# A change to a kernel

A Trainium2 kernel in Tile. Each change is traced through the code before it is run; then its result is given, and at the end why.

## The inputs

From the reference program:

~~~python
D_MODEL = 2048
BATCH = 1
SEQ = 256
DEPTH = 1
N_MIXERS = 4
GROUP_WIDTH = D_MODEL // N_MIXERS
GDN_HEADS = 4
GDN_HEAD_DIM = GROUP_WIDTH // GDN_HEADS
MLSTM_HEADS = 4
MLSTM_HEAD_DIM = GROUP_WIDTH // MLSTM_HEADS
RGLRU_BLOCKS = 4
RGLRU_BLOCK_DIM = GROUP_WIDTH // RGLRU_BLOCKS
RGLRU_C = 8.0
RWKV_HEAD_DIM = 64
RWKV_HEADS = GROUP_WIDTH // RWKV_HEAD_DIM
RWKV_DECAY_LORA = 64
RWKV_A_LORA = 64
RWKV_GATE_LORA = 128
CONV_WIDTH = 4
CHUNK = 64
FFN_HIDDEN = -(-8 * D_MODEL // (3 * 256)) * 256
NORM_EPS = 1e-6
RWKV_LN_EPS = 64e-5
GDN_COLS = 4 * GROUP_WIDTH + 2 * GDN_HEADS
MLSTM_COLS = 4 * GROUP_WIDTH + 2 * MLSTM_HEADS
RGLRU_COLS = 2 * GROUP_WIDTH
RWKV_COLS = 3 * GROUP_WIDTH + RWKV_DECAY_LORA + RWKV_A_LORA + RWKV_GATE_LORA
IN_COLS = GDN_COLS + MLSTM_COLS + RGLRU_COLS + RWKV_COLS
MIXER_SPLITS = [GDN_COLS, GDN_COLS + MLSTM_COLS, GDN_COLS + MLSTM_COLS + RGLRU_COLS]
kernel_name = 'hybrid_parallel_heads_gdn_mlstm_rglru_rwkv7'
~~~

The reference program's inputs, by name, type and shape:

~~~text
x: float32 [1, 256, 2048]
attn_norm: float32 [1, 2048]
w_in: float32 [1, 2048, 6928]
gdn_conv: float32 [1, 4, 1536]
gdn_a_log: float32 [1, 4]
gdn_dt_bias: float32 [1, 4]
gdn_norm: float32 [1, 128]
mlstm_conv: float32 [1, 4, 1024]
mlstm_b_i: float32 [1, 4]
mlstm_b_f: float32 [1, 4]
mlstm_norm: float32 [1, 4, 128]
rglru_conv: float32 [1, 4, 512]
rglru_conv_b: float32 [1, 512]
rglru_w_a: float32 [1, 4, 128, 128]
rglru_b_a: float32 [1, 512]
rglru_w_x: float32 [1, 4, 128, 128]
rglru_b_x: float32 [1, 512]
rglru_lambda: float32 [1, 512]
rwkv_mu: float32 [1, 1792]
rwkv_w0: float32 [1, 512]
rwkv_w2: float32 [1, 64, 512]
rwkv_a0: float32 [1, 512]
rwkv_a2: float32 [1, 64, 512]
rwkv_g2: float32 [1, 128, 512]
rwkv_k_k: float32 [1, 512]
rwkv_k_a: float32 [1, 512]
rwkv_r_k: float32 [1, 8, 64]
rwkv_ln_w: float32 [1, 8, 64]
rwkv_ln_b: float32 [1, 8, 64]
w_out: float32 [1, 2048, 2048]
ffn_norm: float32 [1, 2048]
ffn_w_gate: float32 [1, 2048, 5632]
ffn_w_up: float32 [1, 2048, 5632]
ffn_w_down: float32 [1, 5632, 2048]
final_norm: float32 [2048]
~~~

## The kernel

This version passes the check below. Parts that the changes do not touch are left out, as marked.

~~~python
import math
from contextlib import ExitStack
import concourse.bass as bass
import concourse.tile as tile
from concourse import mybir
F32 = mybir.dt.float32
F32R = mybir.dt.float32r
AF = mybir.ActivationFunctionType
ALU = mybir.AluOpType
PSUM = bass.MemoryType.PSUM
P = 128
T = 256
D = 2048
W = 512
KT = D // P
HID = 5632
HT = HID // P
EPS = 1e-6
LN_EPS = 64e-5
OFF_GDN, OFF_ML, OFF_RG, OFF_RW = 0, 2056, 4112, 5136
CDEC = math.exp(-0.5)
TICKS = 0.65
LAG = 20
UNIT = 1024
PRIO = 20
EPRIO = 40
WARM = 14
TAIL = 3
HOLD = {("rw1", 17): 1, ("gates", 1): 1, ("rg0", 0): 1, ("rg1", 1): 3}
SLOTS = dict(A=14, B=13, L=4, D=16)
NRAW, NHI = 4, 3
RW, RG, GD, ML = OFF_RW, OFF_RG, OFF_GDN, OFF_ML
CHAN = (
    ("attn_norm", 16), ("ffn_norm", 16), ("rwkv_mu", 14), ("rwkv_w0", 4), ("rwkv_a0", 4), ("rwkv_k_k", 4), ("rwkv_k_a", 4), ("rwkv_r_k", 4),
    ("rwkv_ln_w", 4), ("rwkv_ln_b", 4), ("rglru_conv", 16), ("rglru_conv_b", 4), ("rglru_b_a", 4), ("rglru_b_x", 4), ("rglru_lambda", 4),
    ("gdn_norm", 1), ("mlstm_norm", 4), ("gdn_conv", 48), ("mlstm_conv", 32),
)
NCHAN = sum(n for _, n in CHAN)
def plan():
    units = []
    cols = [RW + c for c in range(0, 1792, 256)] + [RG + c for c in range(0, 1024, 256)] + [o + c for o in (GD, ML) for c in range(0, 2048, 256)]
    for c in cols:
        units += [("w_in", k, 4, c, 256) for k in range(0, KT, 4)]
    units += [("w_out", k, 2, c, 512) for c in range(0, D, 512) for k in range(0, KT, 2)]
    for c in range(0, HID, 512):
        units += [(w, k, 2, c, 512) for w in ("ffn_w_gate", "ffn_w_up") for k in range(0, KT, 2)]
    units += [("ffn_w_down", k, 1, c, 1024) for c in range(0, D, 1024) for k in range(HT)]
    return units
UNIT_AT = {u: i for i, u in enumerate(plan())}
def lay_out(inputs):
    import numpy as np
    A = {k: np.asarray(v) if k == "final_norm" else np.asarray(v)[0] for k, v in inputs.items()}
    r = {"x": A["x"], "final_norm": A["final_norm"]}
    r["xT"] = A["x"].T.reshape(KT, P, T).transpose(1, 0, 2)
    r["chan"] = np.concatenate([A[k].reshape(n, P) for k, n in CHAN]).T
    u = np.empty((len(UNIT_AT), P, UNIT), A["w_in"].dtype)
    for (w, k, nk, c, n), i in UNIT_AT.items():
        u[i] = A[w][k * P : (k + nk) * P, c : c + n].reshape(nk, P, n).transpose(1, 0, 2).reshape(P, UNIT)
    r["units"] = u
    g = np.concatenate([A["w_in"][:, o + 2048 : o + 2056] for o in (GD, ML)], axis=1)
    r["gate_w"] = g.reshape(KT, P, 16).transpose(1, 0, 2).reshape(P, 256)
    z = np.zeros(4, g.dtype)
    r["gate_b"] = np.stack([np.concatenate([A["gdn_dt_bias"], z, A["mlstm_b_i"], A["mlstm_b_f"]]), np.concatenate([A["gdn_a_log"], z, z, z])], axis=1)
    r["lora"] = np.concatenate([np.concatenate([A["rwkv_w2"], A["rwkv_a2"]]), A["rwkv_g2"]], axis=1)
    r["rglru"] = np.concatenate([A[k].transpose(1, 0, 2).reshape(P, 512) for k in ("rglru_w_a", "rglru_w_x")], axis=1)
    return {k: np.ascontiguousarray(v) for k, v in r.items()}
class Emitter:
    def __init__(self, ctx, tc, A, out, dbg=None, parts=("rw", "gd", "ml", "rg", "tail", "ffn")):
        self.tc, self.nc, self.A, self.out, self.dbg, self.parts = tc, tc.nc, A, out, dbg or {}, parts
        self.n = self.acc = self.nb = 0
        self.phase = 1
        self.chain = {}
        E = ctx.enter_context
        self.cp = E(tc.tile_pool(name="const", bufs=1))
        self.wp = E(tc.tile_pool(name="wts", bufs=1))
        self.xp = E(tc.tile_pool(name="xp", bufs=1))
        self.dp = E(tc.tile_pool(name="dr", bufs=1, space=bass.MemoryType.DRAM))
        self.pp = E(tc.tile_pool(name="ps", bufs=1, space=PSUM))
        self.gens = []
        self.mix = {}
        self.PT = {}
        self.pe = Lag(self)
    def nm(self, s):
        self.n += 1
        return f"{s}_{self.n}"
    def const(self, shape, name, dt=F32):
        return self.cp.tile(shape, dt, name=name, tag=name)
    def big(self):
        return self.pp.tile([P, 512], F32, name=self.nm("big"), tag="big", bufs=3)
    def mx(self):
        return self.pp.tile([P, 512], F32, name=self.nm("mx"), tag="mx", bufs=4)
    def mxl(self):
        return self.pp.tile([P, 512], F32, name=self.nm("mxl"), tag="mxl", bufs=1)
    def bank(self):
        if self.gens or self.phase == 1:
            return self.big()
        self.nb += 1
        return (self.big, self.mx, self.big, self.mx, self.big, self.mx, self.mxl, self.mx)[self.nb % 8]()
    def init_slots(self, pool, counts):
        self.spool = pool
        self.free_slots = {k: list(range(n)) for k, n in counts.items()}
        self.slot_of = {}
    def S(self, k=1, c="A"):
        key = c if k == 1 else "D"
        if not self.free_slots[key]:
            keys = [x for x in ("A", "B", "L", "D") if self.free_slots[x] and (k == 1 or x == "D")]
            if not keys:
                raise MemoryError(f"no slot for {key}")
            key = keys[0]
        q = self.free_slots[key]
        i = q.pop(0)
        w = 1024 if key == "D" else 512
        t = self.spool.tile([P, w], F32, name=self.nm(f"s{key}{i}"), tag=f"slot{key}{i}")
        if w != 512 * k:
            t = t[:, 0 : 512 * k]
        self.slot_of[id(t)] = (key, i, t)
        return t
    def free(self, *ts):
        for t in ts:
            key, i, _ = self.slot_of.pop(id(t))
            self.free_slots[key].append(i)
    def weights(self, *key):
        with self.tc.high_priority(offset=PRIO):
            return self.halves(self.raw(*key), *key)
    def raw(self, *key):
        raw = self.wp.tile([P, UNIT], F32, name=self.nm("raw"), tag="raw", bufs=NRAW)
        self.ch("sp", self.nc.sync.dma_start, raw, self.A["units"][UNIT_AT[key]])
        return raw
    def halves(self, raw, name, k, nk, c, n):
        nc = self.nc
        hi = self.wp.tile([P, nk, n], F32R, name=self.nm("whi"), tag="whi", bufs=NHI)
        lo = self.wp.tile([P, nk, n], F32R, name=self.nm("wlo"), tag="wlo", bufs=NHI)
        rv = raw.rearrange("p (k n) -> p k n", k=nk)
        self.ch("act", nc.scalar.activation, hi, rv, AF.Copy)
        self.ch("dve", nc.vector.tensor_tensor, lo, rv, hi.bitcast(F32), op=ALU.subtract)
        return hi, lo
    def mm3(self, out, ahi, alo, bhi, blo, start, stop):
        nc = self.nc
        i = nc.tensor.matmul(out, ahi, bhi, start=start, stop=False, skip_group_check=True)
        nc.tensor.matmul(out, ahi, blo, start=False, stop=False, skip_group_check=True)
        self.last_mm = nc.tensor.matmul(out, alo, bhi, start=False, stop=stop, skip_group_check=True)
        return i
    def behind(self):
        return self.tc.issue_after(self.last_mm.ins)
    def tick(self, k=1):
        self.acc += k
        while self.acc >= 1:
            self.acc -= 1
            for g in list(self.gens):
                name, gen, step, hold = g
                if hold:
# ... lines 152 to 155 left out
                except StopIteration:
                    self.gens.remove(g)
                g[2] += 1
                g[3] = HOLD.get((name, g[2]), 0)
    def spawn(self, name, g):
        self.gens.append([name, g, 0, HOLD.get((name, 0), 0)])
    def setup(self):
        nc, A = self.nc, self.A
# ... lines 164 to 166 left out
        for k, n in CHAN:
            self.PT[k] = self.pc[:, c : c + n]
            c += n
        ch = self.ch
        wu = self.const([P, 512], "wu", mybir.dt.bfloat16)
        ch("dve", nc.vector.memset, wu, 0.0)
        ch("act", nc.scalar.activation, self.const([P, 1], "wa"), wu[:, 0:1], AF.Square)
        z = self.mxl()
        for _ in range(WARM):
            ch("pe", nc.tensor.matmul, z, wu[:, 0:P], wu, start=True, stop=True)
        key = lambda g, c: ("w_in", 4 * c, 4, (RW + 1536, RW)[g], 256)
        raws, self.xt = {}, []
        def load(c):
            raws[0, c] = self.raw(*key(0, c))
            t = self.S(2)
            ch("sp", nc.sync.dma_start, t.rearrange("p (k t) -> p k t", k=4), A["xT"][:, 4 * c : 4 * c + 4, :])
            self.xt.append(t)
            raws[1, c] = self.raw(*key(1, c))
        load(0)
        load(1)
        self.nhi = self.xp.tile([P, KT, T], F32R, name="nhi", tag="nhi")
        self.nlo = self.xp.tile([P, KT, T], F32R, name="nlo", tag="nlo")
        self.UH = [(self.S(2), self.S(2)) for _ in range(4)]
        self.un = [tuple(t.bitcast(F32R)[:, (k % 4) * T : (k % 4) * T + T] for t in self.UH[k // 4]) for k in range(KT)]
        banks = [self.big(), self.big()]
        for c in range(4):
            ws = [self.halves(raws[0, c], *key(0, c))]
            for k in range(4 * c, 4 * c + 4):
                u, w = self.xt[c][:, (k % 4) * T : (k % 4) * T + T], self.PT["attn_norm"][:, k : k + 1]
                ch("act", nc.scalar.activation, self.un[k][0], u, AF.Copy, scale=w)
                ch("dve", nc.vector.scalar_tensor_tensor, self.un[k][1], u, w, self.un[k][0].bitcast(F32), op0=ALU.mult, op1=ALU.subtract)
            ws.append(self.halves(raws[1, c], *key(1, c)))
            for g, w in enumerate(ws):
                for l, r in ((0, 0), (0, 1), (1, 0)):
                    for m in range(2):
                        o = banks[g][:, m * T : m * T + T]
                        for kk in range(4):
                            k = 4 * c + kk
                            ch("pe", nc.tensor.matmul, o, w[l][:, kk, m * P : m * P + P], self.un[k][r], start=k == 0 and l == r == m == 0, stop=k == KT - 1 and l == 1, skip_group_check=True)
            if c < 2:
                load(c + 2)
        self.begun = self.chain
        self.chain = None
        self.ss = self.const([P, 2, 4], "ss")
        return banks
    def squares(self, c):
        nc = self.nc
        xs = self.S(2)
        nc.sync.dma_start(xs.rearrange("p (a n) -> p a n", a=2), self.A["x"].rearrange("(a p) d -> p a d", p=P)[:, :, c * 512 : c * 512 + 512])
        nc.scalar.activation(xs[:, 0:512], xs[:, 0:512], AF.Square, accum_out=self.ss[:, 0, c : c + 1])
        nc.vector.scalar_tensor_tensor(xs[:, 512:1024], xs[:, 512:1024], 1.0, xs[:, 512:1024], op0=ALU.mult, op1=ALU.mult, accum_out=self.ss[:, 1, c : c + 1])
        self.free(xs)
        if c == 3:
            self.rs0 = self.rstd(self.ss, "rs0")
    def scales(self, rs):
        nc = self.nc
        z = self.mx()
        for a in range(2):
            nc.tensor.matmul(z[:, a * P : a * P + P], rs[:, a : a + 1].to_broadcast([P, P]), self.ident, start=True, stop=True)
        self.R = self.S()
        nc.vector.tensor_copy(self.R[:, 0:T], z[:, 0:T])
    def ch(self, key, fn, *a, **k):
        last = self.chain.get(key) if self.chain is not None else None
        if last is None:
            i = fn(*a, **k)
        else:
            with self.tc.issue_after(last.ins):
                i = fn(*a, **k)
        if self.chain is not None:
            self.chain[key] = i
        return i
    def normalise(self, u):
        nc = self.nc
        hi, lo = self.nhi[:, 2 * u : 2 * u + 2, :], self.nlo[:, 2 * u : 2 * u + 2, :]
        f = self.xt[u // 2].rearrange("p (k t) -> p k t", k=4)[:, 2 * (u % 2) : 2 * (u % 2) + 2, :]
        for j in range(2):
            nc.vector.scalar_tensor_tensor(f[:, j, :], f[:, j, :], self.PT["attn_norm"][:, 2 * u + j : 2 * u + j + 1], self.R[:, 0:T], op0=ALU.mult, op1=ALU.mult)
        nc.scalar.activation(hi, f, AF.Copy)
        nc.gpsimd.tensor_tensor(lo, f, hi.bitcast(F32), op=ALU.subtract)
    def setup_consts(self):
        nc = self.nc
# ... lines 248 to 271 left out
        exact = self.const([P, 3, P], "exact", F32R)
        for i, t in enumerate((ones, bd, cent)):
            nc.scalar.activation(exact[:, i, :], t, AF.Copy)
        self.onesr, self.bdr, self.centr = (exact[:, i, :] for i in range(3))
        self.free(tmp)
# ... lines 277 to 280 left out
        cv = self.const([P, 8], "cv")
        for i, v in enumerate((1e-6, 4e-6, LN_EPS, -0.5 * math.log(128.0), 1.0)):
            nc.gpsimd.memset(cv[:, i : i + 1], v)
        self.c_eps, self.c_4eps, self.c_lneps, self.c_lnq, self.c_one = (cv[:, i : i + 1] for i in range(5))
    def setup_solver(self):
        nc = self.nc
        self.solver = [self.S(2) for _ in range(3)]
        blk, inv, self.tmp = self.solver
        nc.gpsimd.memset(inv, 0.0)
        nc.gpsimd.memset(inv[:, 0 : 1024 : 33], 1.0)
        self.blk, self.inv = (t.rearrange("p (a b) -> p a b", a=32) for t in (blk, inv))
    def setup_params(self):
        nc, A = self.nc, self.A
        self.lora_ = self.S(2)
        nc.sync.dma_start(self.lora_, A["lora"])
        self.lw, self.g2 = self.lora_[:, 0:512], self.lora_[:, 512:1024]
        hw = self.const([P, 22], "hw")
        nc.vector.tensor_scalar(hw[:, 0:14], self.PT["rwkv_mu"], -1.0, 1.0, op0=ALU.mult, op1=ALU.add)
        nc.vector.tensor_scalar(hw[:, 14:18], self.PT["rwkv_w0"], 0.5, None, op0=ALU.mult)
        nc.vector.tensor_scalar(hw[:, 18:22], self.PT["rwkv_a0"], 0.5, None, op0=ALU.mult)
        self.PT["mu1"], self.PT["w0h"], self.PT["a0h"] = hw[:, 0:14], hw[:, 14:18], hw[:, 18:22]
    def rstd(self, ss, name, ch=lambda key, fn, *a, **k: fn(*a, **k)):
        nc = self.nc
        m = ss.shape[1]
        s1 = self.const([P, m], name + "a")
        ch("dve", nc.vector.reduce_sum, s1, ss, axis=mybir.AxisListType.X)
        ch("dve", nc.vector.tensor_scalar, s1, s1, 1.0 / D, EPS, op0=ALU.mult, op1=ALU.add)
        r = self.const([P, m], name)
        nc.gpsimd.tensor_tensor(r, s1, self.mhalf[:, 0:m], op=ALU.pow)
        return r
    def transpose_in(self, src, wcol, kts):
        nc = self.nc
        kts = list(kts)
        for i in range(0, len(kts), 2):
            t = self.bank()
            for j in range(2):
                for a in range(2):
                    nc.tensor.transpose(t[:, j * T + a * P : j * T + a * P + P], src(a, kts[i + j]), self.ident)
            for j in range(2):
                k = kts[i + j]
                nc.scalar.activation(self.nhi[:, k, :], t[:, j * T : j * T + T], AF.Copy, scale=wcol[:, k : k + 1])
                nc.vector.scalar_tensor_tensor(self.nlo[:, k, :], t[:, j * T : j * T + T], wcol[:, k : k + 1], self.nhi[:, k, :].bitcast(F32), op0=ALU.mult, op1=ALU.subtract)
    def group(self, name, col, tm=False, acts=None, pre=None):
        bank = self.bank()
        acts = acts or [(self.nhi[:, k, :], self.nlo[:, k, :]) for k in range(KT)]
        first = None
        for u in range(4):
            w = self.weights(name, 4 * u, 4, col, 256)
            if pre:
                pre(u)
            for h in range(2):
                hs = slice(h * P, h * P + P)
                for kk in range(4):
                    k = 4 * u + kk
                    if tm:
                        a = (bank[:, h * T : h * T + T], acts[k][0][:, hs], acts[k][1][:, hs], w[0][:, kk, :], w[1][:, kk, :])
                    else:
                        a = (bank[:, h * T : h * T + T], w[0][:, kk, hs], w[1][:, kk, hs], *acts[k])
                    if k == 0 and h == 1:
                        with self.tc.issue_after(first.ins):
                            self.mm3(*a, start=False, stop=False)
                    else:
                        i = self.mm3(*a, start=k == 0, stop=k == KT - 1)
                        first = first or i
            self.tick(TICKS)
        return bank
class Lag:
    def __init__(self, em):
        self.em = em
    def matmul(self, *a, **k):
        with self.em.tc.high_priority(offset=-LAG):
            return self.em.nc.tensor.matmul(*a, **k)
    def transpose(self, *a, **k):
        with self.em.tc.high_priority(offset=-LAG):
            return self.em.nc.tensor.transpose(*a, **k)
def sums(em, mat, t, wait=0):
    nc = em.nc
    hi, lo = em.S(c="B"), em.S(c="B")
    h, l = hi.bitcast(F32R), lo.bitcast(F32R)
    nc.scalar.activation(h, t, AF.Copy)
    nc.gpsimd.tensor_tensor(l, t, hi, op=ALU.subtract)
    for _ in range(wait):
        yield
    z = em.mx()
    em.pe.matmul(z, mat, h, start=True, stop=False)
    em.pe.matmul(z, mat, l, start=False, stop=True)
    em.free(hi, lo)
    return z
class Seq:
    def __init__(self, em):
        self.em, self.last = em, None
    def mm(self, *a, **k):
        nc = self.em.nc
        if self.last is None:
            i = self.em.pe.matmul(*a, skip_group_check=True, **k)
        else:
            with self.em.tc.issue_after(self.last.ins):
                i = self.em.pe.matmul(*a, skip_group_check=True, **k)
        self.last = i
        return i
def evict(f):
    def g(em, *a, **k):
        with em.tc.high_priority(offset=EPRIO):
            return f(em, *a, **k)
    return g
@evict
def shift_mix(em, bank, tiles, R=None):
    nc = em.nc
    X = em.S()
    if R is not None:
        b = em.S()
        nc.vector.tensor_tensor(b.rearrange("p (j t) -> p j t", j=2), bank.rearrange("p (j t) -> p j t", j=2), R[:, 0:T].unsqueeze(1).to_broadcast([P, 2, T]), op=ALU.mult)
        bank = b
    mu, mu1 = em.PT["rwkv_mu"], em.PT["mu1"]
    for j, ti in enumerate(tiles):
        u, o = bank[:, j * T : j * T + T], X[:, j * T : j * T + T]
        nc.scalar.activation(o, u, AF.Copy, scale=mu1[:, ti : ti + 1])
        nc.vector.scalar_tensor_tensor(o[:, 1:T], u[:, 0 : T - 1], mu[:, ti : ti + 1], o[:, 1:T], op0=ALU.mult, op1=ALU.add)
    if R is not None:
        em.free(b)
    return X
def rwkv_lora(em, bank):
    nc = em.nc
    X = shift_mix(em, bank, (12, 13), em.R)
    nc.scalar.activation(X[0:64, 0:T], X[0:64, 0:T], AF.Tanh)
    nc.scalar.activation(X[:, T : 2 * T], X[:, T : 2 * T], AF.Tanh, scale=0.5)
    nc.vector.tensor_scalar(X[:, T : 2 * T], X[:, T : 2 * T], 0.5, 0.5, op0=ALU.mult, op1=ALU.add)
    return X
def rsqrt_ln(em, out, in_, bias, scale=1.0, ebias=0.0):
    nc = em.nc
    nc.scalar.activation(out, in_, AF.Ln, bias=bias, scale=scale)
    nc.scalar.activation(out, out, AF.Exp, scale=-0.5, bias=ebias)
def solve_blocks(em, q0, nq, steps, n=32):
    nc = em.nc
    blk, inv, tmp = em.blk[q0 : q0 + nq], em.inv[q0 : q0 + nq], em.tmp[q0 : q0 + nq]
    for j in range(n - 1):
        a, b = n - 1 - j, j + 1
        tv = tmp[:, 0 : a * b].rearrange("p (x y) -> p x y", x=a)
        col = blk[:, j, j + 1 : n].unsqueeze(2).to_broadcast([nq, a, b])
        row = inv[:, j, 0:b].unsqueeze(1).to_broadcast([nq, a, b])
        nc.vector.tensor_tensor(tv, col, row, op=ALU.mult)
        nc.vector.tensor_tensor(inv[:, j + 1 : n, 0:b], inv[:, j + 1 : n, 0:b], tv, op=ALU.add)
        if j % steps == steps - 1:
            yield
    nc.vector.tensor_copy(blk.rearrange("q s t -> q t s"), inv)
def joint_solve(em, key, q0, nq, steps, free=False):
    nc = em.nc
    while not all((key + "A", h) in em.mix for h in range(2)):
        yield
    yield from solve_blocks(em, q0, nq, steps)
    dt, dtt = (em.dp.tile([nq, 32, 32], F32, name=em.nm("dr"), tag=em.nm("dr")) for _ in range(2))
    nc.sync.dma_start(dt, em.inv[q0 : q0 + nq])
    nc.sync.dma_start(dtt, em.blk[q0 : q0 + nq])
    em.mix[key + "S"] = (dt, dtt)
    if free:
        em.free(*em.solver)
def rwkv_half(em, hf, LX, R, K, V):
    nc = em.nc
    PT = em.PT
    pr = (2 * hf, 2 * hf + 1)
    def halves(t):
        return [t[:, j * T : j * T + T] for j in range(2)]
    def lora(w, x):
        z = em.mx()
        for j in range(2):
            em.pe.matmul(z[:, j * T : j * T + T], w[:, pr[j] * P : pr[j] * P + P], x, start=True, stop=True)
        return z
    z = lora(em.lw[0:64], LX[0:64, 0:T])
    ld = em.S()
    for j in range(2):
        nc.scalar.activation(halves(ld)[j], halves(z)[j], AF.Tanh, scale=0.5, bias=PT["w0h"][:, pr[j] : pr[j] + 1])
    z = lora(em.lw[64:128], LX[64:128, 0:T])
    a = em.S()
    for j in range(2):
        nc.scalar.activation(halves(a)[j], halves(z)[j], AF.Tanh, scale=0.5, bias=PT["a0h"][:, pr[j] : pr[j] + 1])
    nc.vector.tensor_scalar(ld, ld, -0.5 * CDEC, -0.5 * CDEC, op0=ALU.mult, op1=ALU.add)
    nc.vector.tensor_scalar(a, a, 0.5, 0.5, op0=ALU.mult, op1=ALU.add)
    z = lora(em.g2, LX[:, T : 2 * T])
    G = em.S(c="B")
    nc.scalar.activation(G, z, AF.Copy)
    if hf == 1:
        em.free(LX, em.lora_)
    yield
    L = em.S()
# ... lines 465 to 473 left out
    nc.scalar.activation(E2, Lc, AF.Exp, scale=-1.0)
# ... lines 475 to 480 left out
        nc.scalar.activation(halves(sq)[j], halves(K)[j], AF.Square, scale=PT["rwkv_k_k"][:, pr[j] : pr[j] + 1])
# ... lines 482 to 484 left out
    kk = sq
    for j in range(2):
        nc.vector.scalar_tensor_tensor(halves(kk)[j], halves(K)[j], PT["rwkv_k_k"][:, pr[j] : pr[j] + 1], halves(sq)[j], op0=ALU.mult, op1=ALU.mult)
    t1 = em.S(c="B")
    for j in range(2):
        nc.vector.tensor_scalar(halves(t1)[j], halves(a)[j], -1.0, PT["rwkv_k_a"][:, pr[j] : pr[j] + 1], op0=ALU.add, op1=ALU.mult)
    nc.vector.scalar_tensor_tensor(K, t1, 1.0, K, op0=ALU.add, op1=ALU.mult)
    nc.gpsimd.tensor_tensor(a, kk, a, op=ALU.mult)
    AR, KB = em.S(2), em.S(2)
    ARv = AR.rearrange("p (s n) -> p s n", s=2)
    KBv = KB.rearrange("p (u s n) -> p u s n", s=2, n=64)
    def units(t):
        return t.rearrange("p (u n) -> p u n", n=64)
    nc.vector.scalar_tensor_tensor(ARv[:, 0, :], kk, -1.0, E3, op0=ALU.mult, op1=ALU.mult)
# ... lines 499 to 513 left out
    GM = []
    for cc in range(2):
# ... lines 516 to 529 left out
        dr = em.dp.tile([32, 32, 32], F32, name=em.nm("dr"), tag=em.nm("dr")) if cc == 0 else dr
# ... lines 531 to 536 left out
    def gmv(c, h, s):
        return GM[c // 2][:, (c % 2) * 512 + h * P + s * 64 : (c % 2) * 512 + h * P + s * 64 + 64]
    VS, KT_ = em.S(2), em.S(2)
# ... lines 540 to 560 left out
    XT = em.S(2)
# ... lines 562 to 569 left out
    for _ in range(2):
# ... lines 571 to 576 left out
    U = em.S(c="B")
# ... lines 578 to 588 left out
    Y = None
# ... lines 590 to 593 left out
    for c in range(4):
# ... lines 595 to 634 left out
        Y = Yn
# ... lines 636 to 645 left out
    rsqrt_ln(em, y, z, em.c_lneps, scale=1.0 / 64.0)
# ... lines 647 to 656 left out
def conv(em, bank, w, nt, tiles, bias=None):
    nc = em.nc
    X = em.S()
# ... lines 660 to 670 left out
def silu2(em, X, src=None):
    nc = em.nc
    src = X if src is None else src
    th = em.S()
    nc.scalar.activation(th, src, AF.Tanh, scale=0.5)
    nc.vector.scalar_tensor_tensor(X, th, 1.0, src, op0=ALU.add, op1=ALU.mult)
    em.free(th)
def gates_load(em):
    nc, A = em.nc, em.A
    em.gw_ = em.S()
    em.gw = em.gw_[:, 0:256].rearrange("p (k n) -> p k n", k=KT)
# ... lines 682 to 686 left out
    em.gp = gp
    em.rs16 = em.gw_[0:16, 256:512]
    nc.gpsimd.memset(em.rs16, 1.0)
    nc.gpsimd.memset(em.rs16[0:8, 128:129], 0.0)
def gates_mm(em):
# ... lines 692 to 695 left out
    nc.vector.tensor_tensor(glo, em.gw, ghi.bitcast(F32), op=ALU.subtract)
# ... lines 697 to 703 left out
    U, V = g[0:16, 0:T], g[0:16, T : 2 * T]
    N, B = g[0:16, 2 * T : 3 * T], g[0:16, 3 * T : 4 * T]
    nc.scalar.activation(U, o, AF.Identity, bias=gp[:, 0:1])
    nc.scalar.activation(gp[:, 1:2], gp[:, 1:2], AF.Exp)
    nc.scalar.activation(B, U, AF.Tanh, scale=0.5)
    nc.vector.tensor_scalar(B, B, 0.5, 0.5, op0=ALU.mult, op1=ALU.add)
    nc.scalar.activation(N, U, AF.Abs)
    nc.scalar.activation(N, N, AF.Exp, scale=-1.0)
# ... lines 712 to 716 left out
    nc.vector.tensor_tensor_scan(N, em.rs16, V, 0.0, op0=ALU.mult, op1=ALU.add)
    em.free(em.gw_)
    em.ncd = em.dp.tile([4, T], F32, name="ncd", tag="ncd")
# ... lines 720 to 724 left out
    GT = em.const([P, 3, 2, 16], "GT")
    nc.vector.tensor_copy(GT.rearrange("p i a n -> p (i a n)"), t[:, 0:96])
    em.free(g)
    em.ncs = GT[:, 1]
    em.nbeta = em.const([P, 2, 4], "nbeta")
    nc.vector.tensor_scalar(em.nbeta, GT[:, 2, :, 4:8], -1.0, None, op0=ALU.mult)
    em.beta = GT[:, 2, :, 4:8]
    em.neg = em.const([P, 4], "neg")
# ... lines 733 to 735 left out
    em.c = em.const([P, 2, 4], "ccol")
# ... lines 737 to 740 left out
    M = em.S()
    nc.vector.tensor_copy(M[0:4, T : 2 * T], t[0:4, 0:T])
    nc.vector.tensor_tensor_scan(M[0:4, 0:T], M[0:4, T : 2 * T], M[0:4, T : 2 * T], 0.0, op0=ALU.max, op1=ALU.max)
    em.Md = em.dp.tile([4, T], F32, name="Md", tag="Md")
# ... lines 745 to 749 left out
    em.M = em.const([P, 2, 4], "Mcol")
    nc.vector.tensor_copy(em.M.rearrange("p a n -> p (a n)"), t[:, 0:8])
    em.enm = em.const([P, 2, 4], "enm")
    nc.vector.tensor_tensor(em.enm, GT[:, 1, :, 12:16], em.M, op=ALU.subtract)
    nc.vector.tensor_scalar(em.enm, em.enm, 80.0, None, op0=ALU.min)
    nc.scalar.activation(em.enm, em.enm, AF.Exp)
    em.mix["gates"] = 1
def bcast_rows(em, d, hf):
    z = em.S(c="B")
    em.nc.sync.dma_start(z, d[2 * hf : 2 * hf + 2].rearrange("h t -> (h t)").partition_broadcast(P))
    return z
def gdn_half(em, hf, Q, K, V, SZ):
    nc = em.nc
    KQ = em.S(2)
# ... lines 764 to 769 left out
        rsqrt_ln(em, sq, z, em.c_4eps, ebias=bias)
# ... lines 771 to 778 left out
    VT = em.S(c="B")
    nc.scalar.activation(VT, z, AF.Copy, scale=0.5)
# ... lines 781 to 789 left out
    nc.scalar.activation(Dm, Dm, AF.Exp, scale=-1.0)
    QD = em.S(c="B")
# ... lines 792 to 796 left out
    DS, AT, MT = em.S(), em.S(c="B"), em.S(c="B")
    u4 = lambda t: t.rearrange("p (u n) -> p u n", u=4)
    nc.gpsimd.tensor_tensor(u4(DS), u4(Dm), em.strict.unsqueeze(1).to_broadcast([P, 4, P]), op=ALU.mult)
    nc.gpsimd.tensor_tensor(u4(AT), u4(Dm), em.incl.unsqueeze(1).to_broadcast([P, 4, P]), op=ALU.mult)
# ... lines 801 to 809 left out
    KD = em.S(c="B")
# ... lines 811 to 819 left out
    dr = em.dp.tile([16, 32, 32], F32, name=em.nm("dr"), tag=em.nm("dr"))
# ... lines 821 to 829 left out
    X, XT = em.S(c="B"), em.S(c="B")
# ... lines 831 to 837 left out
    for _ in range(4):
        yield
    UU = em.S(c="B")
    zu = em.mx()
    for b in range(2):
        lo, hi = slice(64 * b, 64 * b + 32), slice(64 * b + 32, 64 * b + 64)
# ... lines 844 to 848 left out
        lo, hi = slice(64 * b, 64 * b + 32), slice(64 * b + 32, 64 * b + 64)
# ... lines 850 to 867 left out
    VN = em.S(c="B")
    O = em.S(c="B")
    ss = em.const([P, 2, 2], em.nm("gss"))
    rs = em.const([P, 2, 2], em.nm("grs"))
    S = em.S(c="B")
    def beta_w(zw, c):
        for g in range(2):
            o = slice((2 * g + c) * P, (2 * g + c) * P + P)
            nc.vector.tensor_scalar(VN[:, o], zw[:, g * P : g * P + P], em.beta[:, c, 2 * hf + g : 2 * hf + g + 1], None, op0=ALU.mult)
    def norm_out(zo, c):
        junk = em.S(c="B")
        for g in range(2):
            nc.scalar.activation(junk[:, 0:P], zo[:, g * P : g * P + P], AF.Square, accum_out=ss[:, c, g : g + 1])
        em.free(junk)
        nc.vector.tensor_scalar(ss[:, c], ss[:, c], 1.0 / 128, EPS, op0=ALU.mult, op1=ALU.add)
        nc.gpsimd.tensor_tensor(rs[:, c], ss[:, c], em.mhalf[:, 0:2], op=ALU.pow)
        for g in range(2):
            o = slice((2 * g + c) * P, (2 * g + c) * P + P)
            nc.vector.scalar_tensor_tensor(O[:, o], zo[:, g * P : g * P + P], rs[:, c, g : g + 1], SZ[:, c * T + g * P : c * T + g * P + P], op0=ALU.mult, op1=ALU.mult)
# ... lines 887 to 926 left out
    nc.scalar.activation(O, z, AF.Copy, scale=em.gnh)
    em.free(SZ)
    em.mix["gd", hf] = O
def mlstm_half(em, hf, Q, K, V1, SO, v1s):
# ... lines 931 to 940 left out
    for g in range(2):
        hd = 2 * hf + g
        E = em.S(c="B")
# ... lines 944 to 947 left out
        nc.gpsimd.tensor_tensor(Ed, Ed, em.incl.unsqueeze(1).to_broadcast([P, 2, P]), op=ALU.mult)
# ... lines 949 to 956 left out
        sq.mm(z[:, 129:258], E[:, P:T], V1[:, 0, g, :], start=True, stop=False)
        sq.mm(z[:, 129:258], E[:, T : T + P], V1[:, 1, g, :], start=False, stop=True)
        em.free(E)
        dn = em.const([P, 2], em.nm("dn"))
# ... lines 961 to 965 left out
        for a in range(2):
            o = slice(g * T + a * P, g * T + a * P + P)
            nc.vector.scalar_tensor_tensor(Hs[:, o], zv[:, a, 0:P], dn[:, a : a + 1], SO[:, a * T + g * P : a * T + g * P + P], op0=ALU.mult, op1=ALU.mult)
            nc.scalar.activation(junk[:, 0:P], Hs[:, o], AF.Square, accum_out=ss[:, g, a : a + 1])
# ... lines 970 to 972 left out
        for a in range(2):
            o = slice(g * T + a * P, g * T + a * P + P)
            nc.gpsimd.tensor_scalar(Hs[:, o], Hs[:, o], rs[:, g, a : a + 1], None, op0=ALU.mult)
        yield
# ... lines 977 to 980 left out
    for g in range(2):
        nc.scalar.activation(Hs[:, g * T : g * T + T], z[:, g * T : g * T + T], AF.Copy, scale=em.PT["mlstm_norm"][:, 2 * hf + g : 2 * hf + g + 1])
    em.mix["ml", hf] = Hs
def rglru_prep(em):
# ... lines 985 to 989 left out
    nc.scalar.activation(e, e, AF.Exp, scale=-1.0)
# ... lines 991 to 1002 left out
    em.sp8 = em.const([P, 2, 4], "sp8")
    nc.vector.tensor_scalar(em.sp8[:, 0], w, 8.0, None, op0=ALU.mult)
    nc.vector.tensor_scalar(em.sp8[:, 1], w, -8.0, None, op0=ALU.mult)
def rglru_half(em, hf, X, Gt, wax):
    nc = em.nc
    pr = (2 * hf, 2 * hf + 1)
    hv = lambda t, j: t[:, j * T : j * T + T]
    R, I = em.S(), em.S()
    for wk, bk, dst in ((em.wa, "rglru_b_a", R), (em.wx, "rglru_b_x", I)):
# ... lines 1012 to 1016 left out
    nc.gpsimd.tensor_tensor(I, I, X, op=ALU.mult)
# ... lines 1018 to 1022 left out
        nc.scalar.activation(hv(th, j), hv(R, j), AF.Tanh, scale=em.sp8[:, 0, pr[j] : pr[j] + 1])
    for j in range(2):
        nc.scalar.activation(hv(a, j), hv(R, j), AF.Exp, scale=em.sp8[:, 1, pr[j] : pr[j] + 1])
# ... lines 1026 to 1031 left out
    nc.vector.tensor_tensor(I, I, R, op=ALU.mult)
    nc.vector.memset(a[:, T : T + 1], 0.0)
    H = th
    nc.vector.tensor_tensor_scan(H, a, I, 0.0, op0=ALU.mult, op1=ALU.add)
# ... lines 1036 to 1040 left out
@evict
def gelu2(em, bank):
    nc = em.nc
    g, t = em.S(), em.S()
    nc.scalar.activation(g, bank, AF.Copy, scale=0.5)
    nc.scalar.activation(t, bank, AF.Square)
    nc.vector.tensor_scalar(t, t, 0.044715, 1.0, op0=ALU.mult, op1=ALU.add)
    nc.gpsimd.tensor_tensor(t, t, g, op=ALU.mult)
    nc.scalar.activation(t, t, AF.Tanh, scale=2.0 * math.sqrt(2.0 / math.pi))
    nc.vector.scalar_tensor_tensor(g, t, 1.0, g, op0=ALU.add, op1=ALU.mult)
    em.free(t)
    return g
def split(em, t, n=512):
    nc = em.nc
    hi, lo = em.S(), em.S()
    nc.scalar.activation(hi.bitcast(F32R)[:, 0:n], t[:, 0:n], AF.Copy)
    nc.vector.tensor_tensor(lo.bitcast(F32R)[:, 0:n], t[:, 0:n], hi[:, 0:n], op=ALU.subtract)
    return hi, lo
def w_out(em):
    nc, A = em.nc, em.A
    xin = A["x"].rearrange("(a p) d -> p a d", p=P)
    em.x = {}
    for n in range(2):
        for a in range(2):
            em.x[a, n] = em.S(2)
            nc.sync.dma_start(em.x[a, n], xin[:, a, n * 1024 : n * 1024 + 1024])
    em.xq = {(a, q): em.x[a, q // 2][:, (q % 2) * 512 : (q % 2) * 512 + 512] for a in range(2) for q in range(4)}
    row = {"gd": 0, "ml": 4, "rg": 8, "rw": 12}
    sp = {}
    def run(q, parts):
        banks = [em.bank(), em.bank()]
        for i, (m, hf) in enumerate(parts):
            if (m, hf) not in sp:
                while (m, hf) not in em.mix:
                    em.tick()
                sp[m, hf] = split(em, em.mix[m, hf])
                em.free(em.mix[m, hf])
            hi, lo = (t.bitcast(F32R) for t in sp[m, hf])
            whi, wlo = em.weights("w_out", row[m] + 2 * hf, 2, q * 512, 512)
            for a in range(2):
                for kk in range(2):
                    ts = slice(kk * T + a * P, kk * T + a * P + P)
                    em.mm3(banks[a], hi[:, ts], lo[:, ts], whi[:, kk, :], wlo[:, kk, :], start=i == 0 and kk == 0, stop=i == len(parts) - 1 and kk == 1)
            em.tick(TICKS)
            if q == 3:
                em.free(*sp[m, hf])
        for a in range(2):
            nc.vector.tensor_tensor(em.xq[a, q], em.xq[a, q], banks[a], op=ALU.add)
    early = [(m, h) for m in ("rw", "rg", "gd") for h in range(2)]
    late = [("ml", 0), ("ml", 1)]
    for q in range(4):
        run(q, early)
    ss = em.const([P, 2, 4], "ss1")
    def norm(q):
        em.transpose_in(lambda a, k: em.xq[a, q][:, (k % 4) * P : (k % 4) * P + P], em.PT["ffn_norm"], range(4 * q, 4 * q + 4))
        for a in range(2):
            junk = em.S()
            nc.scalar.activation(junk, em.xq[a, q], AF.Square, accum_out=ss[:, a, q : q + 1])
            em.free(junk)
    for q in range(4):
        run(q, late)
        if q:
            norm(q - 1)
    def last():
        norm(3)
        em.rs1 = em.rstd(ss, "rs1")
    return last
def ffn(em, first):
    nc, A = em.nc, em.A
    H = []
    late = None
    def group(name, col, pre):
        banks = [em.bank(), em.bank()]
        for u in range(KT // 2):
            w = em.weights(name, 2 * u, 2, col, 512)
            pre(u)
            for a in range(2):
                ts = slice(a * P, a * P + P)
                for kk in range(2):
                    k = 2 * u + kk
                    em.mm3(banks[a], em.nhi[:, k, ts], em.nlo[:, k, ts], w[0][:, kk, :], w[1][:, kk, :], start=k == 0, stop=k == KT - 1)
        return banks
    def turn(h):
        H.append(em.S(2))
        for i in range(2):
            z = em.bank()
            for j in range(2):
                for a in range(2):
                    nc.tensor.transpose(z[:, j * T + a * P : j * T + a * P + P], h[a][:, (2 * i + j) * P : (2 * i + j) * P + P], em.ident)
            nc.scalar.activation(H[-1][:, i * 512 : i * 512 + 512], z, AF.Copy)
        em.free(*h)
    for f in range(HID // 512):
        def pre(u):
            if f == 0 and u == 1:
                first()
            if late and u == 2:
                turn(late)
        gb = group("ffn_w_gate", f * 512, pre)
        t = [em.S(), em.S()]
        for a in range(2):
            nc.scalar.activation(t[a], gb[a], AF.Silu, scale=em.rs1[:, a : a + 1])
        ub = group("ffn_w_up", f * 512, lambda u: None)
        for a in range(2):
            nc.vector.scalar_tensor_tensor(t[a], ub[a], em.rs1[:, a : a + 1], t[a], op0=ALU.mult, op1=ALU.mult)
        late = t
    fn = [em.S() for _ in range(4)]
    for n in range(4):
        nc.gpsimd.dma_start(fn[n], A["final_norm"][n * 512 : n * 512 + 512].partition_broadcast(P))
    ss = [em.const([P, 1, 4], f"ssf{a}") for a in range(2)]
    def add(a, q, bank):
        em.ch("dve", nc.vector.tensor_tensor, em.xq[a, q], em.xq[a, q], bank, op=ALU.add)
    def square(a, q):
        junk = em.S()
        em.ch("act", nc.scalar.activation, junk, em.xq[a, q], AF.Square, accum_out=ss[a][:, 0, q : q + 1])
        em.free(junk)
    for n in range(2):
        banks = {(a, j): em.bank() for a in range(2) for j in range(2)}
        tail = []
        def mms(a, j, k, hi, lo, whi, wlo):
            ts, js = slice((k % 2) * T + a * P, (k % 2) * T + a * P + P), slice(j * 512, j * 512 + 512)
            em.mm3(banks[a, j], hi[:, ts], lo[:, ts], whi[:, 0, js], wlo[:, 0, js], start=k == 0, stop=k == HT - 1)
        hs = None
        for k in range(HT):
            if k % 2 == 0:
                if hs and k <= HT - TAIL:
                    em.free(*hs)
                hs = split(em, H[k // 4][:, (k % 4) * T : (k % 4) * T + 512])
            whi, wlo = em.weights("ffn_w_down", k, 1, n * 1024, 1024)
            if n == 0 and k == 2:
                turn(late)
            hi, lo = (t.bitcast(F32R) for t in hs)
            tail.append((k, hi, lo, whi, wlo))
            if n == 0 or k < HT - TAIL:
                for a in range(2):
                    for j in range(2):
                        mms(a, j, *tail[0])
                tail = []
        em.free(*hs)
        for a in range(2):
            for j in range(2):
                for t in tail:
                    mms(a, j, *t)
        if n == 0:
            for a, q in ((0, 0), (0, 1), (1, 0), (1, 1)):
                add(a, q, banks[a, q])
                square(a, q)
                nc.gpsimd.tensor_tensor(em.xq[a, q], em.xq[a, q], fn[q], op=ALU.mult)
    em.chain = {}
    rs = {}
    for step in END:
        a, q = step[1], step[2]
        if step[0] == "add":
            add(a, q, banks[a, q - 2])
        elif step[0] == "sq":
            square(a, q)
        elif step[0] == "rs":
            rs[a] = em.rstd(ss[a], f"rsf{a}", em.ch)
        else:
            xs = em.xq[a, q]
            if q < 2:
                em.ch("act", nc.scalar.activation, xs, xs, AF.Copy, scale=rs[a][:, 0:1])
            else:
                em.ch("dve", nc.vector.scalar_tensor_tensor, xs, xs, rs[a][:, 0:1], fn[q], op0=ALU.mult, op1=ALU.mult)
            nc.sync.dma_start(em.out[a * P : a * P + P, q * 512 : q * 512 + 512], xs)
END = (
# ... lines 1206 to 1208 left out
def hybrid(tc, A, out, dbg=None, parts=("rw", "gd", "ml", "rg", "tail", "ffn")):
    nc = tc.nc
    with ExitStack() as ctx:
        em = Emitter(ctx, tc, A, out, dbg, parts)
        em.init_slots(ctx.enter_context(tc.tile_pool(name="slots", bufs=1)), SLOTS)
        grp = lambda c, **k: em.group("w_in", c, **k)
        lora, r0 = em.setup()
        em.setup_consts()
        with ExitStack() as st:
            for e in ("act", "dve"):
                st.enter_context(tc.issue_after(em.begun[e].ins))
            em.setup_params()
            rglru_prep(em)
        early = {}
        def use(u):
            if u < 2:
                em.squares(2 * u)
                em.squares(2 * u + 1)
            elif u == 2:
                with em.behind():
                    em.scales(em.rs0)
                early["L"] = rwkv_lora(em, lora)
            else:
                early["R"] = shift_mix(em, r0, (0, 1), em.R)
        k0 = grp(RW + 512, acts=em.un, pre=use)
        LX, R0 = early["L"], early["R"]
        def norm(u):
            em.normalise(2 * u)
            em.normalise(2 * u + 1)
        v0 = grp(RW + 1024, acts=em.un, pre=norm)
        K0 = shift_mix(em, k0, (4, 5), em.R)
        V0 = shift_mix(em, v0, (8, 9), em.R)
        em.free(em.R, *em.xt, *(t for u in em.UH for t in u))
        em.setup_solver()
        gates_load(em)
        if "rw" in parts:
            em.spawn("rw0", rwkv_half(em, 0, LX, R0, K0, V0))
            em.spawn("rws", joint_solve(em, "rw", 0, 64, 4))
# ... lines 1247 to 1250 left out
        if "rg" in parts:
# ... lines 1252 to 1254 left out
            for hf in range(2):
                X = conv(em, grp(RG + 256 * hf), em.PT["rglru_conv"], 4, (2 * hf, 2 * hf + 1), bias=em.PT["rglru_conv_b"])
                Gt = gelu2(em, grp(RG + 512 + 256 * hf))
                em.spawn(f"rg{hf}", rglru_half(em, hf, X, Gt, wax))
        if "gd" in parts or "ml" in parts:
            em.spawn("gates", gates_mm(em))
            em.gnh = em.const([P, 1], "gnh")
            nc.vector.tensor_scalar(em.gnh, em.PT["gdn_norm"], 0.5, None, op0=ALU.mult)
        if "gd" in parts:
            for hf in range(2):
                z = grp(GD + 1536 + 256 * hf, tm=True)
                SZ = em.S(c="L")
                silu2(em, SZ, z)
                Q, K, V = (conv(em, grp(GD + 512 * i + 256 * hf), em.PT["gdn_conv"], 12, (4 * i + 2 * hf, 4 * i + 2 * hf + 1)) for i in range(3))
# ... lines 1269 to 1271 left out
        if "ml" in parts:
            for hf in range(2):
# ... lines 1274 to 1276 left out
                b = grp(ML + 1024 + 256 * hf, tm=True)
                nc.scalar.activation(V1[:, :, :, 0:128], b.rearrange("p (a h n) -> p a h n", a=2, h=2), AF.Copy)
                b = grp(ML + 1536 + 256 * hf, tm=True)
                SO = em.S(c="L")
                nc.scalar.activation(SO, b, AF.Tanh, scale=0.5)
                nc.vector.tensor_scalar(SO, SO, 0.5, 0.5, op0=ALU.mult, op1=ALU.add)
                Q, K = (conv(em, grp(ML + 512 * i + 256 * hf), em.PT["mlstm_conv"], 8, (4 * i + 2 * hf, 4 * i + 2 * hf + 1)) for i in range(2))
                em.spawn(f"ml{hf}", mlstm_half(em, hf, Q, K, V1, SO, v1s))
        if dbg:
            while em.gens:
                em.tick()
            for k, t in em.mix.items():
                if isinstance(k, tuple) and k in dbg:
                    nc.sync.dma_start(dbg[k], t)
        if "tail" in parts:
            em.phase = 2
            first = w_out(em)
            if "ffn" in parts:
                ffn(em, first)
def kernel(**inputs):
    import concourse.bacc as bacc
    from concourse.bass_utils import run_bass_kernel_spmd
    nc = bacc.Bacc("TRN2", target_bir_lowering=False, num_devices=1)
    arrays, args = {}, {}
    for name, a in lay_out(inputs).items():
        arrays[f"in_{name}"] = a
        args[name] = nc.dram_tensor(f"in_{name}", a.shape, mybir.dt.from_np(a.dtype), kind="ExternalInput").ap()
    out = nc.dram_tensor("out_y", (T, D), F32, kind="ExternalOutput").ap()
# ... lines 1305 to 1309 left out
~~~

## The check

Each version is built for the chip and then run in the instruction-level simulator with its race detector on. The run must end, and the outputs must be finite and agree with the reference within bounds. A version can fail by a data race, a semaphore race, a deadlock, NaN or inf, wrong values, a read of memory that it has not written, or a refusal by the build. The simulator fills memory that was never written with NaN and refuses most reads of bytes that still belong to an earlier tile. Tile gives a tile its slot at its first write; tiles of one tag take their slots in the order in which the code first writes them, while other ready work may be reordered; a deadlock over slots is found when the kernel is built.

## Change 1, to the kernel above

~~~diff
--- before.py
+++ after.py
@@ -43,9 +43,10 @@
         units += [("w_in", k, 4, c, 256) for k in range(0, KT, 4)]
     units += [("w_out", k, 2, c, 512) for c in range(0, D, 512) for k in range(0, KT, 2)]
     for c in range(0, HID, 512):
-        units += [(w, k, 2, c, 512) for w in ("ffn_w_gate", "ffn_w_up") for k in range(0, KT, 2)]
+        units += [("gate_up", k, i, c, 512) for k in range(0, KT, 2) for i in range(2)]
     units += [("ffn_w_down", k, 1, c, 1024) for c in range(0, D, 1024) for k in range(HT)]
     return units
+SEVEN = (True, False) * 4
 UNIT_AT = {u: i for i, u in enumerate(plan())}
 def lay_out(inputs):
     import numpy as np
@@ -55,6 +56,10 @@
     r["chan"] = np.concatenate([A[k].reshape(n, P) for k, n in CHAN]).T
     u = np.empty((len(UNIT_AT), P, UNIT), A["w_in"].dtype)
     for (w, k, nk, c, n), i in UNIT_AT.items():
+        if w == "gate_up":
+            parts = [A[("ffn_w_gate", "ffn_w_up")[(nk + j) % 2]][(k + j) * P : (k + j) * P + P, c : c + n] for j in range(2)]
+            u[i] = np.concatenate(parts, axis=1)
+            continue
         u[i] = A[w][k * P : (k + nk) * P, c : c + n].reshape(nk, P, n).transpose(1, 0, 2).reshape(P, UNIT)
     r["units"] = u
     g = np.concatenate([A["w_in"][:, o + 2048 : o + 2056] for o in (GD, ML)], axis=1)
@@ -80,6 +85,7 @@
         self.mix = {}
         self.PT = {}
         self.pe = Lag(self)
+        self.sums7 = {}
     def nm(self, s):
         self.n += 1
         return f"{s}_{self.n}"
@@ -320,6 +326,18 @@
                 k = kts[i + j]
                 nc.scalar.activation(self.nhi[:, k, :], t[:, j * T : j * T + T], AF.Copy, scale=wcol[:, k : k + 1])
                 nc.vector.scalar_tensor_tensor(self.nlo[:, k, :], t[:, j * T : j * T + T], wcol[:, k : k + 1], self.nhi[:, k, :].bitcast(F32), op0=ALU.mult, op1=ALU.subtract)
+            if SEVEN[kts[i] // 2]:
+                f, d = self.S(), self.S()
+                for j in range(2):
+                    nc.scalar.activation(f[:, j * T : j * T + T], t[:, j * T : j * T + T], AF.Copy, scale=wcol[:, kts[i + j] : kts[i + j] + 1])
+                a11, a21, a12, a22 = (f[:, q * P : q * P + P] for q in range(4))
+                s1, s2, s3, s4 = (d[:, q * P : q * P + P] for q in range(4))
+                nc.gpsimd.tensor_tensor(s1, a21, a22, op=ALU.subtract)
+                nc.gpsimd.tensor_tensor(s3, a11, a21, op=ALU.subtract)
+                nc.gpsimd.tensor_tensor(s2, s1, a11, op=ALU.subtract)
+                nc.gpsimd.tensor_tensor(s4, s2, a12, op=ALU.add)
+                self.sums7[kts[i]] = split(self, d)
+                self.free(f, d)
     def group(self, name, col, tm=False, acts=None, pre=None):
         bank = self.bank()
         acts = acts or [(self.nhi[:, k, :], self.nlo[:, k, :]) for k in range(KT)]
@@ -1098,6 +1116,8 @@
             nc.scalar.activation(junk, em.xq[a, q], AF.Square, accum_out=ss[:, a, q : q + 1])
             em.free(junk)
     for q in range(4):
+        if q == 3:
+            em.ahead = operands(em, 0, 0)
         run(q, late)
         if q:
             norm(q - 1)
@@ -1105,50 +1125,92 @@
         norm(3)
         em.rs1 = em.rstd(ss, "rs1")
     return last
+def operands(em, f, k):
+    nc, c = em.nc, f * 512
+    a, b = (em.raw("gate_up", k, i, c, 512) for i in range(2))
+    if not SEVEN[k // 2]:
+        a, b = em.halves(a, "", k, 2, c, 512), em.halves(b, "", k, 2, c, 512)
+        return {n: (m[0][:, j, :], m[1][:, j, :]) for n, m, j in (("11", a, 0), ("22", a, 1), ("12", b, 0), ("21", b, 1))}, []
+    g1, u2, u1, g2 = a[:, 0:512], a[:, 512:1024], b[:, 0:512], b[:, 512:1024]
+    t1, t3, t2, t4 = (em.S() for _ in range(4))
+    nc.gpsimd.tensor_tensor(t1, g1, u1, op=ALU.add)
+    nc.gpsimd.tensor_tensor(t3, u2, u1, op=ALU.add)
+    nc.gpsimd.tensor_tensor(t2, t1, u2, op=ALU.add)
+    nc.gpsimd.tensor_tensor(t4, t2, g2, op=ALU.add)
+    m = em.halves(a, "", k, 2, c, 512)
+    ops, held = {"11": (m[0][:, 0, :], m[1][:, 0, :]), "22": (m[0][:, 1, :], m[1][:, 1, :])}, []
+    for n, t in (("t1", t1), ("t3", t3), ("t2", t2), ("21", g2), ("t4", t4)):
+        hi, lo = em.S(), em.S()
+        nc.scalar.activation(hi.bitcast(F32R), t, AF.Copy)
+        (nc.gpsimd if n == "t4" else nc.vector).tensor_tensor(lo.bitcast(F32R), t, hi, op=ALU.subtract)
+        ops[n] = (hi.bitcast(F32R), lo.bitcast(F32R))
+        held += [hi, lo]
+    em.free(t1, t2, t3, t4)
+    return ops, held
 def ffn(em, first):
     nc, A = em.nc, em.A
     H = []
     late = None
-    def group(name, col, pre):
-        banks = [em.bank(), em.bank()]
-        for u in range(KT // 2):
-            w = em.weights(name, 2 * u, 2, col, 512)
-            pre(u)
-            for a in range(2):
-                ts = slice(a * P, a * P + P)
-                for kk in range(2):
-                    k = 2 * u + kk
-                    em.mm3(banks[a], em.nhi[:, k, ts], em.nlo[:, k, ts], w[0][:, kk, :], w[1][:, kk, :], start=k == 0, stop=k == KT - 1)
-        return banks
-    def turn(h):
+    def turned(h):
         H.append(em.S(2))
         for i in range(2):
-            z = em.bank()
+            z = em.bank() if not em.open else em.big()
             for j in range(2):
                 for a in range(2):
                     nc.tensor.transpose(z[:, j * T + a * P : j * T + a * P + P], h[a][:, (2 * i + j) * P : (2 * i + j) * P + P], em.ident)
             nc.scalar.activation(H[-1][:, i * 512 : i * 512 + 512], z, AF.Copy)
-        em.free(*h)
+            if i:
+                em.free(*h)
+            yield
+    em.open = True
+    steps = [(f, k) for f in range(HID // 512) for k in range(0, KT, 2)]
+    ahead = em.ahead
     for f in range(HID // 512):
-        def pre(u):
-            if f == 0 and u == 1:
+        bank = dict(p1=em.big(), p5=em.big(), p7=em.big(), p6=em.mx(), p2=em.mx(), p3=em.mx(), p4=em.mx(), p8=em.mxl())
+        begun = set()
+        turns = turned(late) if late else iter(())
+        for k in range(0, KT, 2):
+            w, held = ahead
+            steps.pop(0)
+            ahead = operands(em, *steps[0]) if steps else None
+            if f == 0 and k == 2:
                 first()
-            if late and u == 2:
-                turn(late)
-        gb = group("ffn_w_gate", f * 512, pre)
-        t = [em.S(), em.S()]
-        for a in range(2):
-            nc.scalar.activation(t[a], gb[a], AF.Silu, scale=em.rs1[:, a : a + 1])
-        ub = group("ffn_w_up", f * 512, lambda u: None)
-        for a in range(2):
-            nc.vector.scalar_tensor_tensor(t[a], ub[a], em.rs1[:, a : a + 1], t[a], op0=ALU.mult, op1=ALU.mult)
-        late = t
+            tok = {n: (em.nhi[:, kk, ts], em.nlo[:, kk, ts]) for n, kk, ts in (("11", k, slice(0, P)), ("21", k, slice(P, T)), ("12", k + 1, slice(0, P)), ("22", k + 1, slice(P, T)))}
+            if SEVEN[k // 2]:
+                for q in range(4):
+                    tok[f"s{q + 1}"] = tuple(t.bitcast(F32R)[:, q * P : q * P + P] for t in em.sums7[k])
+                todo = [("p1", "11", "11"), ("p5", "s1", "t1"), ("p7", "s3", "t3"), ("p6", "s2", "t2"), ("p2", "12", "21"), ("p3", "s4", "22"), ("p4", "22", "t4")]
+            else:
+                todo = [("p2", "11", "11"), ("p2", "12", "21"), ("p3", "11", "12"), ("p3", "12", "22"), ("p4", "21", "11"), ("p4", "22", "21"), ("p8", "21", "12"), ("p8", "22", "22")]
+            if k == KT - 2:
+                c11, c21, c12, c22 = (em.S() for _ in range(4))
+                nc.scalar.activation(c11, bank["p1"], AF.Copy)
+                nc.vector.tensor_tensor(c21, bank["p6"], c11, op=ALU.add)
+                nc.vector.tensor_tensor(c12, bank["p5"], c21, op=ALU.subtract)
+                nc.vector.tensor_tensor(c21, bank["p7"], c21, op=ALU.add)
+                nc.vector.tensor_tensor(c22, bank["p5"], c21, op=ALU.subtract)
+            for i, (b, l, r) in enumerate(todo):
+                em.mm3(bank[b], *tok[l], *w[r], start=b not in begun, stop=k == KT - 2 and i % 2 == 1)
+                begun.add(b)
+                if k == KT - 2 and i in (3, 5):
+                    next(turns, None)
+            em.free(*held)
+        for t, b in ((c11, "p2"), (c12, "p3"), (c21, "p4"), (c22, "p8")):
+            nc.vector.tensor_tensor(t, bank[b], t, op=ALU.add)
+        for a, (g, u) in enumerate(((c11, c12), (c21, c22))):
+            nc.scalar.activation(g, g, AF.Silu, scale=em.rs1[:, a : a + 1])
+            nc.gpsimd.tensor_tensor(g, g, u, op=ALU.mult)
+        em.free(c12, c22)
+        late = (c11, c21)
+    em.open = False
+    for t in em.sums7.values():
+        em.free(*t)
     fn = [em.S() for _ in range(4)]
     for n in range(4):
         nc.gpsimd.dma_start(fn[n], A["final_norm"][n * 512 : n * 512 + 512].partition_broadcast(P))
     ss = [em.const([P, 1, 4], f"ssf{a}") for a in range(2)]
     def add(a, q, bank):
-        em.ch("dve", nc.vector.tensor_tensor, em.xq[a, q], em.xq[a, q], bank, op=ALU.add)
+        em.ch("dve", nc.vector.scalar_tensor_tensor, em.xq[a, q], bank, em.rs1[:, a : a + 1], em.xq[a, q], op0=ALU.mult, op1=ALU.add)
     def square(a, q):
         junk = em.S()
         em.ch("act", nc.scalar.activation, junk, em.xq[a, q], AF.Square, accum_out=ss[a][:, 0, q : q + 1])
@@ -1167,7 +1229,8 @@
                 hs = split(em, H[k // 4][:, (k % 4) * T : (k % 4) * T + 512])
             whi, wlo = em.weights("ffn_w_down", k, 1, n * 1024, 1024)
             if n == 0 and k == 2:
-                turn(late)
+                for _ in turned(late):
+                    pass
             hi, lo = (t.bitcast(F32R) for t in hs)
             tail.append((k, hi, lo, whi, wlo))
             if n == 0 or k < HT - TAIL:
~~~

### Trace

**Step 1. The diff, hunk by hunk.**
- `plan`: FFN gate and up units become `("gate_up", k, i, c, 512)`, same count and size. `SEVEN` alternates True and False over the eight pairs of k.
- `lay_out`: unit i holds weight `(i + j) % 2`, row block k+j.
- `__init__`: dict `sums7`.
- `transpose_in`: for True pairs, slot tiles f and d, four GpSimd sums, and one `split` kept in `sums7`.
- `w_out`: `operands(em, 0, 0)` before `run(3, late)`.
- `operands`: two raws, one or two whi/wlo pairs, up to 14 slot tiles.
- `ffn`: eight accumulators: three `big`, four `mx`, one `mxl`. `turned` is a generator. `first()` is called at k == 2.
- `add`: now multiplies by `rs1`. The down loop runs `turned(late)` to its end.

**Step 2. Are the packed blocks named rightly?** For i = 0, j = 0 and 1 give gate[k] and up[k+1]. For i = 1 they give up[k] and gate[k+1]. The seven-product branch reads g1, u2 from a and u1, g2 from b. The plain branch maps "11" and "22" to a, "12" and "21" to b. Both agree with the packing.

**Step 3. Does the seven-product algebra hold?** With s1 = a21-a22, s2 = s1-a11, t1 = b11+b12 and t2 = t1+b22:
- p5-p6-p1 = a11·b12 + a11·b22 - s1·b22. Adding p3 = (s1-a11+a12)·b22 leaves a11·b12 + a12·b22.
- p1+p6+p7 = a21·b11 - a22·(b11+b12+b22). Adding p4 = a22·(b11+b12+b22+b21) gives a21·b11 + a22·b21.
- p5 minus that same sum is a21·b12 + a22·b22.
- p1+p2 is the first output.

The plain pairs add into p2, p3, p4 and p8, which are the banks added last. The values are right.

**Step 4. Start and stop flags.** At k = 0, `start=b not in begun` is true once for p1, p5, p7, p6, p2, p3 and p4. p8 starts at k = 2, i = 6. Each has its own bank, so no start clears a neighbour. p1, p5, p6 and p7 never get stop, because k = 14 is a plain pair. The Trainium skill's PSUM page says that `last_mm` has no observable effect and that a synchronised partial read is allowed; `mm3` also passes `skip_group_check=True`. Nothing printed turns this into a failure.

**Step 5. Does the Python slot allocator run out?** There are 31 single slots and 16 D slots. A True `operands` call peaks at 4 + 10 = 14. At `run(3, late)` the visible holders are 4 late split tiles, 4 tiles of `sums7` and these 14, so 22. In a later f, at k = 14: 8 for `sums7`, 2 for late, 14 at the operand peak, so 24; after `em.free(t1, t2, t3, t4)` the four c tiles bring it back to 24. D holds 4 for `em.x` and at most 11 for H, so 15. No MemoryError follows from these counts, given that the mixers' slots are back.

**Step 6. Raw and half buffers.** At k = 2 the current pair holds two whi and the next True pair takes one, which fits NHI = 3. At k = 12 it is one plus two. Two raws per operand call fit NRAW = 4. During `run(3, late)` the prefetched pair holds one whi, leaving two to rotate. No cycle here.

**Step 7. Operand rules and scaling.** The new GpSimd instructions read and write only slot or raw tiles, all SBUF. Each VectorE combine has one PSUM input. H now lacks the rs1 factor on up, and `add` applies `em.rs1[:, a : a + 1]` per token partition to the down product, which restores it.

**Step 8. Which PSUM banks are held at f = 0, k = 0?** The seven products write p1, p5, p7 (all three `big`) and p6, p2, p3, p4 (all four `mx`). These are first writes, so seven banks are taken. Only `mxl` can be free, until p8 is written by k = 2's matmuls. The reads of p1, p5, p6 and p7 stand under `if k == KT - 2`; p2, p3 and p4 are read after the k loop. Hence no `big` or `mx` is released before the k = 12 matmuls (for `big` and p6) or k = 14 (for the other `mx`).

**Step 9. Does anything ask for a bank in between?** At k = 2, `first()` runs `norm(3)`, which calls `transpose_in` for kts 12 to 15. That takes `t = self.bank()` twice. `bank` is unchanged and does not look at `em.open`; only `turned` does. With generators left it gives `big`. Otherwise it walks (big, mx, big, mx, big, mx, mxl, mx).

**Step 10. Can both calls land on `mxl`?** The tuple has `mxl` once in eight, and the calls are consecutive values of `nb`. Whatever the unseen part of `tick` leaves in `gens`, at least one transpose bank is `big` or `mx`.

**Step 11. Could that tile go ahead of an accumulator?** Tiles of one tag are first written in code order, and the accumulators of k = 0 come earlier. The transpose tile must wait for a release of its tag. If it is `big`, it waits for p1, p5 or p7 to finish, which needs the k = 12 products. Those read `em.nhi[:, 12, ...]`, `em.nhi[:, 13, ...]` and `sums7[12]`. If it is `mx`, the earliest release is p6's, behind its k = 12 product with s2, or p2 to p4 behind k = 14.

**Step 12. Who writes these operands?** Only `norm(3)` writes the current `nhi` columns 12 to 15 from the FFN input. If the first transpose got `mxl`, columns 12 and 13 and `sums7[12]` could appear, so this needs a second look. The second transpose is then `mx`, the next tuple entry. p6 could be evicted only by the combine coded at k = 14, after its k = 12 product, and that product now has its operands. p6's last reader, the c21 add, needs only p6 and c11, so this phase of `nb` might escape.

**Step 13. Which phase of `nb` applies?** The late runs take 8 calls, and norms 0 to 2 take 6. The early runs take up to 8, fewer by those made while generators lived. If all 22 counted, `norm(3)` would make calls 23 and 24, indices 7 and 0: `mx`, then `big`. The early `run(0)` takes its two banks before its part loop, when the `ml1` generator just spawned is still live, so two use `big` uncounted; that gives 20, and indices 5 and 6: `mx`, then `mxl`. If generators outlive further runs the count falls by twos: 18 gives 3, 4; 16 gives 1, 2; 14 gives 7, 0. The escape needs indices 6 and 7, an odd first index of neither kind, since every earlier user takes banks in pairs. The first transpose is thus always `mx` or `big`, and columns 12 and 13 wait behind it. The cycle closes.

**Step 14. The later `turned` calls.** In the f loop they use `em.big()` at k = 14 after p1, p5 and p7 have been read, so they close.

**Step 15. Weighing.** The arithmetic, slot counts and scaling hold up. The transposes of `norm(3)` wait for a bank whose release needs their own result, on every schedule. The forecast is a slot deadlock found when the kernel is built.

Verdict before the run: it deadlocks (chance of passing: 5 in 100).

### Result

The version deadlocked.

~~~text
DeadlockException: Deadlock detected!
Tile mx_900_6045 (needed by I-6046, InstMatmult from kernel.py::324) is waiting for a slot of tag 'mx' of pool 'ps' (bufs=4); all of that tag's slots are held by mx_871_5971, mx_872_5972, mx_873_5973, mx_874_5974.
Tile big_905_6066 (needed by I-6067, InstMatmult from kernel.py::324) is waiting for a slot of tag 'big' of pool 'ps' (bufs=3); all of that tag's slots are held by big_868_5968, big_869_5969, big_870_5970.
Tile raw_956_6294 (needed by I-6295, InstDMACopy from kernel.py::237) is waiting for a slot of tag 'raw' of pool 'wts' (bufs=4); all of that tag's slots are held by raw_914_6141, raw_915_6143, raw_938_6234, raw_939_6236.
If the tiles on a line above must be live at the same time, raise bufs= for their tag or give some of them another tag.
  line 1368, in kernel: with tile.TileContext(nc) as tc:
~~~

## Trying a fix

Steps 8 to 13 found this: mx_900_6045 and big_905_6066 are the two transpose tiles of `norm(3)`; mx_871 to mx_874 and big_868 to big_870 are the accumulators. A repair can supply a bank nobody holds: `mxl`, whose tile p8 is first written after `first()`.

~~~diff
--- before.py
+++ after.py
@@ -87,4 +87,5 @@
         self.pe = Lag(self)
         self.sums7 = {}
+        self.open = False
     def nm(self, s):
         self.n += 1
@@ -319,5 +320,5 @@
         kts = list(kts)
         for i in range(0, len(kts), 2):
-            t = self.bank()
+            t = self.mxl() if self.open else self.bank()
             for j in range(2):
                 for a in range(2):
~~~

Both transposes of `norm(3)` now take `mxl` in turn, each released by reads coded before p8's first write, so the seven other accumulators no longer matter. The raw line should go with the cycle: raws and halves peak at four and three, which fit. Slot order is unchanged. The remaining risk is a fault that the deadlock hid, such as reading p1, p5, p6 and p7 without a stop, or the rounding of the seven products. A pass is likely. Chance of passing: 83 in 100.

The patched version passed the check.

The run confirms that the wait in `norm(3)` was the only fault the check meets; the patched version was not run on a chip. The patch cures the fault and keeps the seven products. Both transposes share `mxl`, so the second, and p8's first product, wait for the previous readers. Calling `first()` at `k == 0` would likely do too, untested. `self.open = False` was not tested alone. The sentence "Slot order is unchanged" holds for the SBUF slots only: in PSUM the two transposes move to `mxl`, and since they no longer advance `nb`, each later `bank()` call takes the tuple entry two places earlier.

## Why change 1 failed

The rule, from the settled Tile behaviour and the message: a tile keeps its slot until its last access, read or write, has finished, and the next tile of a full tag waits. If, for every tile that holds a slot of that tag, that last reader depends on what the waiting tile produces, no order exists. The original kernel was protected because only the two banks of one `group` were open when `first()` ran. The raw wait is likely a consequence.

On a chip. The build stops while the instructions are being ordered, so no program exists and nothing reaches a chip.

The trace in hindsight. The forecast was right. Steps 8, 9 and 11 decided it: seven banks held, two more requested by `norm(3)`, and the release behind products that read its output.

Step 13 is false in "that gives 20, and indices 5 and 6: `mx`, then `mxl`". The message shows `mx` then `big`, which 18, 16 or 14 calls give and 20 does not. 22 calls would give it too, but `em.spawn` adds `ml1` right before `w_out`, so the first two calls are uncounted, as the step says. How long the generators live after that rests on the left-out lines; the step's conclusion that the first transpose never gets `mxl` stands. Its phrase "an odd first index of neither kind" is also wrong: the escape's first index, 6, is even, while banks taken in pairs always give `norm(3)` an odd first index.

The failing run left steps 3, 4 and 7 (values, flags, scaling) open, since that version was never simulated. The patched version changes none of those lines and passed, which bears them out within the bounds of the check.

To carry over. When a change keeps tiles, such as PSUM accumulators, open across a loop, list every other request for a slot of their tags inside that loop, including those of a deferred call such as `first()`, and check whether any slot of the tag can be released without what that request produces.
